# A change to a kernel

A Trainium2 kernel in raw Bass. Each change is traced through the code before it is run; then its result is given, and at the end why.

## The inputs

From the reference program:

~~~python
D_MODEL = 1024
BATCH = 1
SEQ = 1024
DEPTH = 1
D_MIX = D_MODEL
CONV_GROUPS = 4
CONV_WIDTH = D_MIX // 4
CONV_K = 3
SB_HEADS = 6
SB_HEAD_DIM = 64
SB_WIDTH = SB_HEADS * SB_HEAD_DIM
SB_BLOCK = 128
GLA_HEADS = 4
GLA_WIDTH = D_MIX - CONV_WIDTH - SB_WIDTH
GLA_DV = GLA_WIDTH // GLA_HEADS
GLA_DK = GLA_DV // 2
GLA_KEY_WIDTH = GLA_HEADS * GLA_DK
GLA_GATE_RANK = 16
GLA_GATE_NORM = 16.0
GLA_CHUNK = 64
PROJ_SIZES = (CONV_WIDTH, CONV_WIDTH, CONV_WIDTH,
              SB_WIDTH, SB_WIDTH, SB_WIDTH,
              GLA_KEY_WIDTH, GLA_KEY_WIDTH, GLA_WIDTH, GLA_WIDTH, GLA_GATE_RANK)
D_PROJ = 3 * CONV_WIDTH + 3 * SB_WIDTH + 2 * GLA_KEY_WIDTH + 2 * GLA_WIDTH + GLA_GATE_RANK
N_EXPERTS = 16
N_GROUPS = 4
EXPERTS_PER_GROUP = N_EXPERTS // N_GROUPS
TOP_K = 2
D_EXPERT = 512
ALPHA = (2 * DEPTH) ** 0.25
BETA = (8 * DEPTH) ** -0.25
LN_EPS = 1e-5
RMS_EPS = 1e-6
kernel_name = "hybrid_conv_sb_gla_grouped_moe_deepnorm"
_drawn_inputs = setup_inputs
def setup_inputs(seed: int = 0) -> dict:
    key = jax.random.key(seed)
    ks = jax.random.split(key, 20)
    f32 = jnp.float32
    nrm = lambda k, shape, s: jax.random.normal(k, shape, f32) * s
    x = nrm(ks[0], (BATCH, SEQ, D_MODEL), 1.0)
    w_in = nrm(ks[1], (DEPTH, D_MODEL, D_PROJ), D_MODEL ** -0.5)
    conv_w = nrm(ks[2], (DEPTH, CONV_K, CONV_WIDTH), CONV_K ** -0.5)
    conv_b = nrm(ks[3], (DEPTH, CONV_WIDTH), 0.01)
    gla_w_gate2 = nrm(ks[4], (DEPTH, GLA_GATE_RANK, GLA_KEY_WIDTH), GLA_GATE_RANK ** -0.5)
    gla_b_gate = nrm(ks[5], (DEPTH, GLA_KEY_WIDTH), 0.01)
    gla_norm_w = 1.0 + nrm(ks[6], (DEPTH, GLA_DV), 0.01)
    w_out = nrm(ks[7], (DEPTH, D_MIX, D_MODEL), D_MIX ** -0.5 * BETA)
    ln1_g = 1.0 + nrm(ks[8], (DEPTH, D_MODEL), 0.01)
    ln1_b = nrm(ks[9], (DEPTH, D_MODEL), 0.01)
    router_w = nrm(ks[10], (D_MODEL, N_EXPERTS), D_MODEL ** -0.5)
    router_bias = nrm(ks[11], (N_EXPERTS,), 0.01)
    w1 = nrm(ks[12], (DEPTH, N_EXPERTS, D_MODEL, D_EXPERT), D_MODEL ** -0.5)
    w3 = nrm(ks[13], (DEPTH, N_EXPERTS, D_MODEL, D_EXPERT), D_MODEL ** -0.5)
    w2 = nrm(ks[14], (DEPTH, N_EXPERTS, D_EXPERT, D_MODEL), D_EXPERT ** -0.5 * BETA)
    ln2_g = 1.0 + nrm(ks[15], (DEPTH, D_MODEL), 0.01)
    ln2_b = nrm(ks[16], (DEPTH, D_MODEL), 0.01)
    return {"x": x, "w_in": w_in, "conv_w": conv_w, "conv_b": conv_b,
            "gla_w_gate2": gla_w_gate2, "gla_b_gate": gla_b_gate, "gla_norm_w": gla_norm_w,
            "w_out": w_out, "ln1_g": ln1_g, "ln1_b": ln1_b,
            "router_w": router_w, "router_bias": router_bias,
            "w1": w1, "w3": w3, "w2": w2, "ln2_g": ln2_g, "ln2_b": ln2_b}
def setup_inputs(seed=0):
    import zlib
    import numpy as np
    out = dict(_drawn_inputs(seed))
    spreads = {}
    factors = {'conv_b': 6.544, 'gla_b_gate': 7.431, 'gla_norm_w': 5.377, 'ln2_g': 5.728, 'ln2_b': 5.715}
    for name, (base, spread) in spreads.items():
        noise = np.random.default_rng([zlib.crc32(name.encode()), seed]).standard_normal(out[name].shape)
        drawn = base * np.exp(spread * noise) if base else spread * noise
        out[name] = __import__('jax').numpy.asarray(drawn.astype(out[name].dtype))
    for name, factor in factors.items():
        out[name] = (out[name] * factor).astype(out[name].dtype)
    return out
~~~

## The kernel

This version passes the check below. Parts that the changes do not touch are left out, as marked.

~~~python
import math
import concourse.bass as bass
from concourse import mybir
from contextlib import ExitStack
F32, F32R, BF16 = mybir.dt.float32, mybir.dt.float32r, mybir.dt.bfloat16
I32, U32 = mybir.dt.int32, mybir.dt.uint32
ALU = mybir.AluOpType
ACT = mybir.ActivationFunctionType
AX = mybir.AxisListType
P = 128
D = 1024
T = 1024
NT = T // P
NK = D // P
CONV_W = D // 4
CONV_K = 3
SB_H, SB_D = 6, 64
SB_W = SB_H * SB_D
GLA_H, GLA_DV, GLA_DK, GLA_R, GLA_C = 4, 96, 48, 16, 64
GLA_W = GLA_H * GLA_DV
GLA_KW = GLA_H * GLA_DK
OFF = {}
# ... lines 23 to 27 left out
D_PROJ = _at
GATE_NORM = 16.0
CLAMP = 40.0
RMS_EPS = 1e-6
LN_EPS = 1e-5
ALPHA = 2 ** 0.25
NPAIR = SB_H // 2
T_FIRST = [("gq", 0), ("gk", 0), ("gq", 1), ("gk", 1), ("sq", 0), ("sk", 0)]
N_PIECES = ["g_v", "g_g", "sb_v"]
FILL = [("sq", 1), ("sk", 1), ("cc", 0), ("ch", 0), ("sq", 2), ("sk", 2), ("cb", 0), ("cc", 1), ("ch", 1), ("cb", 1)]
NCHUNK_T = len(T_FIRST)
CHUNK_N0 = NCHUNK_T
CHUNK_F0 = NCHUNK_T + 3 * len(N_PIECES)
NCHUNK = CHUNK_F0 + len(FILL)
SECOND = range(CHUNK_N0 + 3, CHUNK_N0 + 6)
# ... lines 43 to 45 left out
NFILL = FILL_F0 + 2 * len(FILL)
GG_FIRST, GG_LAST = FILL_N0 + NT, FILL_N0 + 2 * NT
UNITS = [(p, i, h) for p in range(NPAIR) for i in range(NT) for h in range(2)]
NU = len(UNITS)
HALVES = [0]
for _p, _i, _h in UNITS:
    HALVES.append(HALVES[-1] + (1 if _i < 4 else 2))
QUARTER = {}
# ... lines 54 to 60 left out
CONV_STEP = {}
# ... lines 62 to 67 left out
def ev_before(f):
    return f - max(0, min(f, GG_LAST) - GG_FIRST)
def gg_before(f):
    return max(0, min(f, GG_LAST) - GG_FIRST)
NE, NGRP = 16, 4
EPG = NE // NGRP
DE = 512
NF = DE // P
TW = 160
TR = TW - P
MAXPASS = -(-T // TW)
NROW = MAXPASS * NE * TW
NPIECE = 3 * NF
BIG = float(1 << 20)
def build(nc, I, out):
    ctx = ExitStack()
    with ctx:
        base = 16512
        def at(name, offset, shape, dt=F32):
            return nc.alloc_sbuf_tensor_at(name, shape, dt, offset=base + offset)
        def sem(name):
            return ctx.enter_context(nc.semaphore(name))
        K = 1024
# ... lines 91 to 105 left out
        R = 148 * K
# ... lines 107 to 117 left out
        E = at("E", R, [P, 2, T])
        SP = at("SP", R + 8 * K, [P, 2, T])
# ... lines 120 to 133 left out
        pp = [ctx.enter_context(nc.psum_tensor(f"bank{i}", [P, 512], F32)) for i in range(2)]
        pz = [ctx.enter_context(nc.psum_tensor(f"pz{i}", [P, 1024], F32)) for i in range(2)]
        pa_ = ctx.enter_context(nc.psum_tensor("bank6", [P, 512], F32))
        po = ctx.enter_context(nc.psum_tensor("bank7", [P, 512], F32))
# ... lines 138 to 153 left out
        SMALL = {F32: 4, U32: 4, I32: 4, BF16: 2}
        place = [R + 48 * K]
        def small(name, shape, dt=F32):
            place[0] += -place[0] % 32
            t = at(name, place[0], shape, dt)
            place[0] += math.prod(shape[1:]) * SMALL[dt]
            return t
# ... lines 161 to 175 left out
        oneb = small("oneb", [P, P], BF16)
        idxA = small("idxA", [P, 1], U32)
        idxB = small("idxB", [TR, 1], U32)
        cstat = small("cstat", [P, NT, 2, 6])
        cmv = small("cmv", [P, NT, 2])
        crs = small("crs", [P, NT, 2])
        M = 96 * K
        assert place[0] <= R + 53 * K
        rt = lambda n, o, s, dt=F32: at(n, M + o, s, dt)
        place[0] = M
        rs = small("rs", [P, NT, NE])
        rsel = small("rsel", [P, NT * NGRP, EPG])
        rpair = small("rpair", [P, NT * NGRP, 6])
# ... lines 189 to 192 left out
        rmask = small("rmask", [P, NT, NE])
# ... lines 194 to 196 left out
        rpos = small("rpos", [P, NT + 1, NE])
        rrow = small("rrow", [P, NT, NE])
        rtmp = small("rtmp", [P, NT, NE])
        rr12 = small("rr12", [P, 2, NT])
        rmax = small("rmax", [P, 1])
        rnp = small("rnp", [P, 1])
        er = at("er", R, [P, NPIECE, D])
        eh = at("eh", 0, [P, NPIECE, D], F32R)
        el = at("el", 48 * K, [P, NPIECE, D], F32R)
        xgA = rt("xgA", 6 * K, [P, D])
        xgB = rt("xgB", 10 * K, [TR, D])
        xT2 = rt("xT2", 14 * K, [P, NK, 2, TW], F32R)
        cross = rt("cross", 24 * K, [P, 2, 2, TW])
# ... lines 210 to 214 left out
        yB = rt("yB", 42 * K, [TR, D])
        yBl = rt("yBl", 46 * K, [TR, D])
        cy1 = at("cy1", 0, [P, NT, D])
        cy2 = at("cy2", 32 * K, [P, NT, D])
        cx = at("cx", R, [P, NT, D])
        lnq = at("lnq", R + 32 * K, [P, 2, D])
        x1_dram = nc.dram_tensor("x1_scratch", [T, D], F32).ap()
        y_dram = nc.dram_tensor("y_scratch", [NROW, D], F32).ap()
        idl_dram = nc.dram_tensor("slot_tokens", [NROW, 1], U32).ap()
        ob = [[pp[0][:, :], pp[1][:, :]], [pz[0][:, 0:512], pz[0][:, 512:1024]]]
        xb = [pa_[:, 0:2 * TW], po[:, 0:2 * TW]]
        names = ("xt_ps xt_hi xt_lo w_in0 w_in1 wg_in w_hi_ok w_lo_ok proj_ps proj_ev gg_ev "
                 "const_in const_ok gate_ps n_ok m_ok ge_ok gl_ok gsp_ok cs_ok gexp_ok gmul_ok dec_ok sc_ps kt_ps kteN_ok sT_ok "
                 "kv_ps st_ok o_ps gsq_ok gms_ok rstd_ok gy_ok gyT_ps gyT_ev gs_ok "
                 "z_ps zc_ok e_ok ln_ok sp_ok spm_ok sfx_ok arg_ok a_ok am_ok aT_ps aT_ev o_done o_ev conv_ok ggs_ok stored").split()
        names += [f"x_in{i}" for i in range(NT)]
        names += ("wo_in0 wo_in1 wo_in2 wo_in3 wo_hi_ok wo_lo_ok xr_in0 xr_in1 lnp_in mixh_ok mixl_ok ob_ps res_ok bn_ok lrs_ok x1_ok x1_st0 x1_st1 "
                  "x1t_ps x1t_ev lg_ps rexp_ok route_step mask_ok pos_ps route_ok tokc_ok idl_z idl_st0 idl_st1 idx_in pool_go zrow_ok y_zero xg_in "
                  "piece_done eh_ok el_ok cross_ok sum_ok sil_ok h_ok hh_ok hl_ok xtr_ps xTh_ok xTl_ok rowsA_ps yA0_ev yA1_ev yBl_ok yB_ev y_out "
                  "lnq_in c1_ok c2_ok cres_ok cbn_ok clr_ok cnb_ok cnorm_ok cout_ok cgain_ok clast_ok cfin_ok out_st").split()
        names += [f"e_in{p}" for p in range(NPIECE)]
        names += [f"{n}{i}" for n in ("cx_in", "cg_in") for i in range(NT)]
        S = {n: sem(n) for n in names}
        block = ctx.enter_context(nc.Block())
        hs = [0, 64]
        def w_cols(n):
            if n < CHUNK_F0:
                m = n - CHUNK_N0
                return OFF[N_PIECES[m // 3]] + P * (m % 3)
            kind, j = FILL[n - CHUNK_F0]
            return OFF[{"sq": "sb_q", "sk": "sb_k", "cc": "c_c", "ch": "c_h", "cb": "c_b"}[kind]] + P * j
        def slot_of(n):
            return (w_hi2, w_lo2, n - SECOND[0]) if n in SECOND else (w_hi, w_lo, n % 3)
        def raw_chunk(n):
            return w_rawg[:, n, :, :].rearrange("p k c -> p (k c)") if n < 4 else w_raw[:, n % 2, :]
# ... lines 250 to 253 left out
        def load_expert(sp, j, e, first=False):
            b = NE * j + e
            for p in range(NPIECE):
                if not first:
                    sp.wait_ge(S["el_ok"], NPIECE * b - NPIECE + p + 1)
                if p < 2 * NF:
                    src = (w1v, w3v)[p % 2][:, bass.ds(e, 1), :, (p // 2) * P:(p // 2 + 1) * P]
                    dst = er[:, p:p + 1, :].rearrange("p e (k f) -> p e k f", k=NK)
                else:
                    src = w2v[:, bass.ds(e, 1), p - 2 * NF, :]
                    dst = er[:, p:p + 1, :]
                sp.dma_start(dst, src).then_inc(S[f"e_in{p}"], 16)
        def passes_of(eng, one_pass):
            one_pass(0)
            eng.wait_ge(S["route_ok"], 3)
            n = eng.value_load(npi[0:1, 0:1], min_val=1, max_val=MAXPASS)
            with eng.If(n > 1):
                with eng.Fori(1, n) as j:
                    one_pass(j)
            return n
        def experts_of(eng, j, block):
            block(NE * j, True)
            with eng.Fori(1, NE - 1) as e:
                block(NE * j + e, True)
            block(NE * j + NE - 1, False)
        def first_block(b):
            return isinstance(b, int) and b == 0
        def norm_stats(dve, buf, s, src, n, done, i, read):
            dve.wait_ge(S[src], n)
            for h in range(2):
                dve.bn_stats(bns[:, h, :], buf[:, s, h * 512:h * 512 + 512]).then_inc(S[done], 1)
            dve.wait_ge(S[done], 4 * i + 2)
            dve.bn_aggr(bna[:, :], bns[:, :, :].rearrange("p a b -> p (a b)")).then_inc(S[done], 1)
            dve.wait_ge(S[done], 4 * i + 3)
            dve.tensor_scalar(rst[:, 0:1], bna[:, 1:2], LN_EPS, None, ALU.add).then_inc(S[done], 1)
        POOL_GAIN = [i for i in range(NT - 1) if i % 3 != 2]
        def gain_and_bias(pool, i):
            pool.wait_ge(S["lnq_in"], 32)
            if i in POOL_GAIN:
                pool.wait_ge(S["cnorm_ok"], i + 1)
                pool.tensor_tensor(cx[:, i, :], cx[:, i, :], lnq[:, 0, :], ALU.mult).then_inc(S["cgain_ok"], 1)
                pool.wait_ge(S["cgain_ok"], POOL_GAIN.index(i) + 1)
            else:
                pool.wait_ge(S["cout_ok"], i + 1 - sum(j <= i for j in POOL_GAIN))
            pool.tensor_tensor(cx[:, i, :], cx[:, i, :], lnq[:, 1, :], ALU.add).then_inc(S["cfin_ok"], 1)
        @block.sync
        def _(sp):
# ... lines 301 to 330 left out
            for i in range(NT):
# ... lines 332 to 334 left out
                if i == 1:
                    sp.wait_ge(S["o_ev"], NPAIR * NT)
                    sp.wait_ge(S["arg_ok"], NU)
                    sp.wait_ge(S["aT_ev"], HALVES[NU])
                    sp.wait_ge(S["conv_ok"], 10)
                    load_expert(sp, 0, 0, first=True)
                if i >= 1:
                    sp.wait_ge(S["x1_ok"], 3 * i)
                    sp.dma_start(x1_dram[(i - 1) * P:i * P, :], x1[:, (i - 1) % 2, :]).then_inc(S[f"x1_st{(i - 1) % 2}"], 16)
            sp.wait_ge(S["x1_ok"], 3 * NT)
            sp.dma_start(x1_dram[(NT - 1) * P:NT * P, :], x1[:, (NT - 1) % 2, :]).then_inc(S[f"x1_st{(NT - 1) % 2}"], 16)
            with sp.Fori(1, NE) as e:
                load_expert(sp, 0, e)
            sp.wait_ge(S["route_ok"], 3)
            npass = sp.value_load(npi[0:1, 0:1], min_val=1, max_val=MAXPASS)
            with sp.If(npass > 1):
                with sp.Fori(1, npass) as j:
                    with sp.Fori(0, NE) as e:
                        load_expert(sp, j, e)
            sp.wait_ge(S["el_ok"], npass * (NPIECE * NE))
            for i in range(NT):
                sp.dma_start(cx[:, i, :], x1_dram[i * P:(i + 1) * P, :]).then_inc(S[f"cx_in{i}"], 16)
            for a, name in enumerate(("ln2_g", "ln2_b")):
                sp.dma_start(lnq[:, a, :], I[name][0].partition_broadcast(P)).then_inc(S["lnq_in"], 16)
            for i in range(NT):
                if i < NT - 1:
                    sp.wait_ge(S["cfin_ok"], i + 1)
                else:
                    sp.wait_ge(S["clast_ok"], 1)
                sp.dma_start(out[0, i * P:(i + 1) * P, :], cx[:, i, :]).then_inc(S["out_st"], 16)
            sp.wait_ge(S["out_st"], 16 * NT)
        @block.gpsimd
        def _(pool):
# ... lines 368 to 383 left out
            for u, (p, i, h) in enumerate(UNITS):
                own = slice(i * P, (i + 1) * P)
                pool.wait_ge(S["sp_ok"], u + 1)
                pool.affine_select(SP[:, u % 2, own], SP[:, u % 2, own], [[-1, P]], ALU.is_gt, 0.0,
                                   base=0, channel_multiplier=1).then_inc(S["spm_ok"], 1)
                pool.wait_ge(S["a_ok"], u + 1)
                pool.affine_select(SP[:, u % 2, own], SP[:, u % 2, own], [[-1, P]], ALU.is_gt, 0.0,
                                   base=0, channel_multiplier=1).then_inc(S["am_ok"], 1)
            pool.wait_ge(S["aT_ev"], HALVES[NU])
            pool.memset(zidl[:, :], 0).then_inc(S["tokc_ok"], 1)
            pool.memset(trib[:, :], 1.0).then_inc(S["tokc_ok"], 1)
            pool.memset(oneb[:, :], 1.0).then_inc(S["tokc_ok"], 1)
            pool.iota(tok[:, :], [[P, NT]], base=0, channel_multiplier=1).then_inc(S["tokc_ok"], 1)
            pool.iota(ecol[:, :], [[TW, NE]], base=0, channel_multiplier=0, allow_small_or_imprecise_dtypes=True).then_inc(S["tokc_ok"], 1)
            pool.iota(rank0[:, :], [[-1, EPG]], base=EPG - 1, channel_multiplier=0, allow_small_or_imprecise_dtypes=True).then_inc(S["tokc_ok"], 1)
            pool.iota(passes[:, :], [[TW, MAXPASS - 1]], base=TW, channel_multiplier=0, allow_small_or_imprecise_dtypes=True).then_inc(S["tokc_ok"], 1)
            pool.wait_ge(S["tokc_ok"], 7)
            pool.affine_select(trib[:, :], trib[:, :], [[1, P]], ALU.is_gt, 0.0, base=0, channel_multiplier=-1).then_inc(S["tokc_ok"], 1)
            pool.dma_start(idl_dram.rearrange("(p c) o -> p (c o)", p=P), zidl[:, :]).then_inc(S["idl_z"], 16)
            pool.wait_ge(S["idl_z"], 16)
            def scatter(c):
                pool.wait_ge(S["route_ok"], 2 + c)
                for i in range(NT):
                    pool.indirect_dma_start(idl_dram, bass.IndirectOffsetOnAxis(rows_u[:, c, i:i + 1], 0), tok[:, i:i + 1], None,
                                            bounds_check=NROW - 1, oob_is_err=True).then_inc(S[f"idl_st{c}"], 16)
            scatter(0)
            for s in range(2):
                pool.wait_ge(S[f"x1_st{s}"], 16 * (NT // 2))
            pool.wait_ge(S["idl_st0"], 16 * NT)
            def gather(b):
                pool.dma_start(idxA[:, :], idl_dram[bass.ds(b * TW, P), :]).then_inc(S["idx_in"], 16)
                pool.dma_start(idxB[:, :], idl_dram[bass.ds(b * TW + P, TR), :]).then_inc(S["idx_in"], 16)
                pool.wait_ge(S["idx_in"], 32 * b + 32)
                pool.wait_ge(S["xtr_ps"], NF * b)
                pool.sem_inc(S["pool_go"], 1)
                pool.indirect_dma_start(xgA[:, :], None, x1_dram, bass.IndirectOffsetOnAxis(idxA[:, 0:1], 0)).then_inc(S["xg_in"], 16)
                pool.indirect_dma_start(xgB[:, :], None, x1_dram, bass.IndirectOffsetOnAxis(idxB[:, 0:1], 0)).then_inc(S["xg_in"], 16)
                pool.wait_ge(S["xg_in"], 32 * b + 32)
                pool.sem_inc(S["pool_go"], 1)
            def store(b):
                pool.wait_ge(S["yA0_ev"], b + 1)
                pool.wait_ge(S["yA1_ev"], b + 1)
                pool.dma_start(y_dram[bass.ds(b * TW, P), :], yA[:, :]).then_inc(S["y_out"], 16)
                pool.wait_ge(S["yB_ev"], 2 * b + 2)
                pool.dma_start(y_dram[bass.ds(b * TW + P, TR), :], yB[:, :]).then_inc(S["y_out"], 16)
            def pool_pass(j):
                gather(NE * j)
                if isinstance(j, int):
                    scatter(1)
                    pool.wait_ge(S["idl_st1"], 16 * NT)
                gather(NE * j + 1)
                with pool.Fori(2, NE) as e:
                    gather(NE * j + e)
                    store(NE * j + e - 2)
                store(NE * j + NE - 2)
                store(NE * j + NE - 1)
            pool_pass(0)
            npass = pool.value_load(npi[0:1, 0:1], min_val=1, max_val=MAXPASS)
            with pool.If(npass > 1):
                pool.memset(xgA[:, :], 0.0).then_inc(S["zrow_ok"], 1)
                pool.wait_ge(S["zrow_ok"], 1)
                with pool.Fori(NE * TW // P, NROW // P) as r:
                    pool.dma_start(y_dram[bass.ds(r * P, P), :], xgA[:, :]).then_inc(S["y_zero"], 16)
                pool.wait_ge(S["y_zero"], 16 * ((NROW - NE * TW) // P))
                with pool.Fori(1, npass) as j:
                    pool_pass(j)
            def token_rows(src):
                for i in range(NT):
                    for c, buf in ((0, cy1), (1, cy2)):
                        pool.indirect_dma_start(buf[:, i, :], None, src, bass.IndirectOffsetOnAxis(rows_u[:, c, i:i + 1], 0))\
                            .then_inc(S[f"cg_in{i}"], 16)
            pool.wait_ge(S["y_out"], npass * (32 * NE))
            pool.sem_inc(S["pool_go"], 1)
# ... lines 457 to 462 left out
        def mm3(pe, dst, k_first, k_last, lhs, rhs, ks):
            for k in ks:
                lh, ll = lhs(k)
                rh, rl = rhs(k)
                pe.matmul(dst, lh, rh, start=(k == k_first), stop=False)
                pe.matmul(dst, lh, rl, start=False, stop=False)
                last = pe.matmul(dst, ll, rh, start=False, stop=(k == k_last))
            return last
        def qk_of(p):
            return qk0 if p % 2 == 0 else qk1
        @block.tensor
        def _(pe):
            def wait_bank(f):
                if f >= 2:
                    if GG_FIRST <= f - 2 < GG_LAST:
                        pe.wait_ge(S["gg_ev"], gg_before(f - 1))
                    else:
                        pe.wait_ge(S["proj_ev"], ev_before(f - 1))
            def t_fill(n, f, half, ks):
                hi, lo, s = slot_of(n)
                ns = slice(half * 512, half * 512 + 512)
                if ks[0] == 0:
                    wait_bank(f)
                    if half == 0:
                        pe.wait_ge(S["w_lo_ok"], n + 1)
                last = mm3(pe, pp[f % 2][:, :], 0, NK - 1,
                           lambda k: (hi[:, s, k * P:(k + 1) * P], lo[:, s, k * P:(k + 1) * P]),
                           lambda k: (xT_hi[:, k, ns], xT_lo[:, k, ns]), ks)
                return last
            def t_piece(n, f0):
                for half in range(2):
                    last = t_fill(n, f0 + half, half, range(NK))
                    last.then_inc(S["proj_ps"], 1)
            def n_tile(m, t):
                f = FILL_N0 + NT * m + t
                wait_bank(f)
                if t == 0:
                    pe.wait_ge(S["w_lo_ok"], CHUNK_N0 + 3 * m + 3)
                ts = slice(t * P, (t + 1) * P)
                hi, lo, _ = slot_of(CHUNK_N0 + 3 * m)
                mm3(pe, pp[f % 2][:, 0:GLA_W], 0, NK - 1,
                    lambda k: (xT_hi[:, k, ts], xT_lo[:, k, ts]),
                    lambda k: (hi[:, :, k * P:(k + 1) * P], lo[:, :, k * P:(k + 1) * P]),
                    range(NK)).then_inc(S["proj_ps"], 1)
# ... lines 507 to 583 left out
            def z_of(u):
# ... lines 585 to 595 left out
                W = (i + 1) * P
# ... lines 597 to 600 left out
            def pv_of(u):
                p, i, h = UNITS[u]
                pe.wait_ge(S["aT_ev"], HALVES[u + 1])
                if h == 0 and u >= 2:
                    pe.wait_ge(S["o_ev"], (u // 2))
                for j in range(i + 1):
                    last = pe.matmul(po[64 * h:64 * h + 64, 0:P], sv[:, j, (2 * p + h) * SB_D:(2 * p + h + 1) * SB_D],
                                     aT[:, u % 2, j, :], start=(j == 0), stop=(j == i))
                last.then_inc(S["o_done"], 1)
            def t_of(u, half):
                p, i, h = UNITS[u]
                g = HALVES[u] + half
                if g >= 1:
                    pe.wait_ge(S["aT_ev"], g)
                if half == 0:
                    pe.wait_ge(S["am_ok"], u + 1)
                js = range(4 * half, min(i + 1, 4 * half + 4))
                for j in js:
                    last = pe.transpose(pa_[:, (j % 4) * P:(j % 4 + 1) * P], SP[:, u % 2, j * P:(j + 1) * P], ident[:, :])
                last.then_inc(S["aT_ps"], 1)
# ... lines 621 to 640 left out
            for i in range(NT + 2):
# ... lines 642 to 669 left out
                if i >= 2:
                    c = i - 2
                    if c == 0:
                        pe.wait_ge(S["lnp_in"], 16 * 4)
                    pe.wait_ge(S["x1t_ev"], c + 1)
                    for k in range(NK):
                        last = pe.matmul(pa_[:, c * NE:(c + 1) * NE], x1T[:, k, :], rw[:, k, :], start=(k == 0), stop=(k == NK - 1))
                    last.then_inc(S["lg_ps"], 1)
            pe.wait_ge(S["tokc_ok"], 8)
            pe.wait_ge(S["mask_ok"], 1)
            rk = po[:, 0:(NT + 1) * NE]
            pe.matmul(rk, zb[:, 0:P], zb[:, 0:(NT + 1) * NE], start=True, stop=False, skip_group_check=True)
            pe.matmul(po[:, 0:NT * NE], trib[:, :], rmb[:, :, :], start=False, stop=False, skip_group_check=True)
            for j in range(NT):
                last = pe.matmul(po[:, (j + 1) * NE:(NT + 1) * NE], oneb[:, :], rmb[:, j:j + 1, :].to_broadcast([P, NT - j, NE]),
                                 start=False, stop=(j == NT - 1), skip_group_check=True)
            last.then_inc(S["pos_ps"], 1)
            def x_transposes(b, rounds):
                pe.wait_ge(S["xg_in"], 32 * b + 32)
                for r in rounds:
                    if r >= 2:
                        pe.wait_ge(S["xTl_ok"], 4 * b + r - 1)
                    for dd in range(2):
                        d = 2 * r + dd
                        pe.transpose(xb[r % 2][:, dd * TW:dd * TW + P], xgA[:, d * P:(d + 1) * P], ident[:, :])
                        last = pe.transpose(xb[r % 2][:, dd * TW + P:(dd + 1) * TW], xgB[:, d * P:(d + 1) * P], ident[0:TR, 0:TR])
                    last.then_inc(S["xtr_ps"], 1)
            def pe_block(b, nxt):
                pe.wait_ge(S["xTl_ok"], 4 * b + 4)
# ... lines 699 to 738 left out
            def pe_pass(j):
                x_transposes(NE * j, range(4))
                experts_of(pe, j, pe_block)
            passes_of(pe, pe_pass)
        def last_fill(n):
            if n < CHUNK_N0:
                return 2 * n + 2
            if n < CHUNK_F0:
                return FILL_N0 + NT * ((n - CHUNK_N0) // 3 + 1)
            return FILL_F0 + 2 * (n - CHUNK_F0) + 2
        def wait_raw(eng, n):
            if n < 4:
                eng.wait_ge(S["wg_in"], 16 * 9)
            else:
                eng.wait_ge(S[f"w_in{n % 2}"], 16 * ((n - 4) // 2 + 1))
        @block.scalar
        def _(act):
# ... lines 756 to 769 left out
            def split_hi(n):
                wait_raw(act, n)
                before = n - 6 if CHUNK_N0 + 6 <= n < CHUNK_N0 + 9 else n - 3
                if n >= 3 and n not in SECOND:
                    act.wait_ge(S["proj_ps"], last_fill(before))
                hi, _, s = slot_of(n)
                act.activation(hi[:, s, :], raw_chunk(n), ACT.Copy).then_inc(S["w_hi_ok"], 1)
            def evac(f, dst, scale=1.0, cols=512):
                act.wait_ge(S["proj_ps"], f + 1)
                act.activation(dst, pp[f % 2][:, 0:cols], ACT.Copy, scale=scale).then_inc(S["proj_ev"], 1)
# ... lines 780 to 846 left out
            def softplus_of(u):
                W = (UNITS[u][1] + 1) * P
                act.wait_ge(S["zc_ok"], u + 1)
                act.activation(E[:, u % 2, 0:W], E[:, u % 2, 0:W], ACT.Exp).then_inc(S["e_ok"], 1)
                act.wait_ge(S["e_ok"], u + 1)
                act.activation(E[:, u % 2, 0:W], E[:, u % 2, 0:W], ACT.Ln, bias=1.0).then_inc(S["ln_ok"], 1)
            def weights_of(u):
                W = (UNITS[u][1] + 1) * P
                act.wait_ge(S["arg_ok"], u + 1)
                act.activation(SP[:, u % 2, 0:W], SP[:, u % 2, 0:W], ACT.Exp).then_inc(S["a_ok"], 1)
            def weights_out(u, half):
                i = UNITS[u][1]
                lo, hi = 4 * half, min(i + 1, 4 * half + 4)
                act.wait_ge(S["aT_ps"], HALVES[u] + half + 1)
                if half == 0 and u >= 2:
                    act.wait_ge(S["o_done"], u - 1)
                act.activation(aT[:, u % 2, lo:hi, :], pa_[:, 0:(hi - lo) * P].rearrange("p (j t) -> p j t", t=P),
                               ACT.Copy).then_inc(S["aT_ev"], 1)
            def evac_fill(f):
                kind, j = FILL[f // 2]
                hsl = slice((f % 2) * 512, (f % 2) * 512 + 512)
                if kind in ("sq", "sk"):
                    dst = qk_of(j)[:, 0 if kind == "sq" else 1, hsl]
                    if j == 2:
                        act.wait_ge(S["z_ps"], 2 * NT)
                else:
                    dst = conv_in[:, {"cc": 0, "ch": 1, "cb": 2}[kind], hsl]
                    if j == 1:
                        act.wait_ge(S["conv_ok"], 5 if kind == "cb" else 4)
                evac(FILL_F0 + f, dst, SB_D ** -0.5 if kind == "sq" else 1.0)
            def split_wo_hi(k):
                if k == 0:
                    act.wait_ge(S["proj_ps"], NFILL)
                act.wait_ge(S[f"wo_in{k % 4}"], 16 * (k // 4 + 1))
                act.activation(wo_hi[:, k, :], wo_raw[k % 4], ACT.Copy).then_inc(S["wo_hi_ok"], 1)
# ... lines 882 to 904 left out
            def mix_hi(i):
                if i == 0:
                    act.wait_ge(S["conv_ok"], 10)
                    act.wait_ge(S["gyT_ev"], NT)
                act.wait_ge(S["o_ev"], 2 * NT + i + 1)
                if i >= 2:
                    act.wait_ge(S["ob_ps"], 2 * (i - 1))
                act.activation(mixh[:, i % 2, :, :], mix[:, :, i * P:(i + 1) * P], ACT.Copy).then_inc(S["mixh_ok"], 1)
# ... lines 913 to 937 left out
            def piece_hi(b, p):
                act.wait_ge(S[f"e_in{p}"], 16 * b + 16)
                if not (isinstance(b, int) and b == 0):
                    act.wait_ge(S["piece_done"], NPIECE * b - NPIECE + p + 1)
                act.activation(eh[:, p, :], er[:, p, :], ACT.Copy).then_inc(S["eh_ok"], 1)
            def x_hi(b, rounds=range(4)):
                for r in rounds:
                    act.wait_ge(S["xtr_ps"], 4 * b + r + 1)
                    act.activation(xT2[:, 2 * r:2 * r + 2, 0, :], xb[r % 2].rearrange("p (d t) -> p d t", d=2), ACT.Copy).then_inc(S["xTh_ok"], 1)
# ... lines 947 to 979 left out
            def act_pass(j):
                b0 = NE * j
                if isinstance(j, int):
                    act.wait_ge(S["ob_ps"], 2 * NT)
                    act.wait_ge(S["res_ok"], 2 * NT)
                for p in range(NPIECE):
                    piece_hi(b0, p)
                    if p == 5:
                        x_hi(b0)
                experts_of(act, j, act_block)
# ... lines 990 to 1005 left out
        def _(dve):
            def split_lo(n):
                dve.wait_ge(S["w_hi_ok"], n + 1)
                hi, lo, s = slot_of(n)
                dve.tensor_tensor(lo[:, s, :], raw_chunk(n), hi[:, s, :].bitcast(F32), ALU.subtract)\
                    .then_inc(S["w_lo_ok"], 1)
# ... lines 1012 to 1098 left out
            def clamp_of(u):
                W = (UNITS[u][1] + 1) * P
                dve.wait_ge(S["z_ps"], u + 1)
                dve.tensor_scalar(E[:, u % 2, 0:W], pz[u % 2][:, 0:W], CLAMP, None, ALU.min).then_inc(S["zc_ok"], 1)
# ... lines 1103 to 1120 left out
            def softplus_max(u):
                W = (UNITS[u][1] + 1) * P
                dve.wait_ge(S["ln_ok"], u + 1)
                if u >= 2:
                    dve.wait_ge(S["aT_ps"], HALVES[u - 1])
                dve.tensor_tensor(SP[:, u % 2, 0:W], pz[u % 2][:, 0:W], E[:, u % 2, 0:W], ALU.max).then_inc(S["sp_ok"], 1)
            def arg_of(u):
                W = (UNITS[u][1] + 1) * P
                dve.wait_ge(S["spm_ok"], u + 1)
                dve.tensor_tensor_scan(E[:, u % 2, 0:W][:, ::-1], SP[:, u % 2, 0:W][:, ::-1], SP[:, u % 2, 0:W][:, ::-1], 0.0,
                                       ALU.add, ALU.max).then_inc(S["sfx_ok"], 1)
                dve.wait_ge(S["sfx_ok"], u + 1)
                dve.tensor_tensor(SP[:, u % 2, 0:W], pz[u % 2][:, 0:W], E[:, u % 2, 0:W], ALU.subtract).then_inc(S["arg_ok"], 1)
            def split_wo_lo(k):
                dve.wait_ge(S["wo_hi_ok"], k + 1)
                dve.tensor_tensor(wo_lo[:, k, :], wo_raw[k % 4], wo_hi[:, k, :].bitcast(F32), ALU.subtract).then_inc(S["wo_lo_ok"], 1)
# ... lines 1137 to 1155 left out
            def mix_lo(i):
                dve.wait_ge(S["mixh_ok"], i + 1)
                dve.tensor_tensor(mixl[:, i % 2, :, :], mix[:, :, i * P:(i + 1) * P], mixh[:, i % 2, :, :].bitcast(F32), ALU.subtract)\
                    .then_inc(S["mixl_ok"], 1)
# ... lines 1160 to 1162 left out
            for i in range(NT):
# ... lines 1164 to 1167 left out
                if i >= 2:
                    dve.wait_ge(S[f"x1_st{s}"], 16 * (i // 2))
                    dve.wait_ge(S["x1t_ps"], i - 1)
                for half in range(2):
                    hsl = slice(half * 512, half * 512 + 512)
                    dve.wait_ge(S["ob_ps"], 2 * i + half + 1)
                    dve.scalar_tensor_tensor(x1[:, s, hsl], xres[:, s, hsl], ALPHA, ob[s][half], ALU.mult, ALU.add).then_inc(S["res_ok"], 1)
                norm_stats(dve, x1, s, "res_ok", 2 * i + 2, "bn_ok", i, "lrs_ok")
                dve.wait_ge(S["lrs_ok"], 2 * i + 2)
                dve.tensor_scalar(x1[:, s, :], x1[:, s, :], bna[:, 0:1], rst[:, 1:2], ALU.subtract, ALU.mult).then_inc(S["x1_ok"], 1)
                if i == 0:
                    dve.wait_ge(S["lnp_in"], 16 * 4)
# ... lines 1180 to 1183 left out
            def link(ins):
                step[0] += 1
                ins.then_inc(S["route_step"], 1)
                dve.wait_ge(S["route_step"], step[0])
            def grp(t_):
                return t_[:, :, :].rearrange("p i (g j) -> p (i g) j", j=EPG)
            bc = lambda t_, n: t_.unsqueeze(1).to_broadcast([P, n, t_.shape[-1]])
            dve.wait_ge(S["rexp_ok"], 1)
            dve.wait_ge(S["tokc_ok"], 8)
            dve.wait_ge(S["mixl_ok"], NT)
            link(dve.tensor_scalar(rs[:, :, :], rs[:, :, :], 1.0, None, ALU.add))
            link(dve.reciprocal(rs[:, :, :], rs[:, :, :]))
            link(dve.tensor_tensor(rsel[:, :, :].rearrange("p (i g) j -> p i (g j)", g=NGRP), rs[:, :, :], bc(rb[:, :], NT), ALU.add))
            dve.tensor_tensor(rpair[:, :, 0:3], rsel[:, :, 0:3], rsel[:, :, 1:4], ALU.add).then_inc(S["route_step"], 1)
            dve.tensor_tensor(rpair[:, :, 3:5], rsel[:, :, 0:2], rsel[:, :, 2:4], ALU.add).then_inc(S["route_step"], 1)
            step[0] += 2
            link(dve.tensor_tensor(rpair[:, :, 5:6], rsel[:, :, 0:1], rsel[:, :, 3:4], ALU.add))
            link(dve.tensor_reduce(rgs[:, :, :].rearrange("p i g -> p (i g)"), rpair[:, :, :], AX.X, ALU.max))
            def ranks(v, r, n):
                link(dve.tensor_copy(r, bc(rank0[:, :], n)))
                for d in range(1, EPG):
                    m = EPG - d
                    ge = rge[:, 0:n, 0:m]
                    link(dve.tensor_tensor(ge, v[:, :, 0:m], v[:, :, d:EPG], ALU.is_ge))
                    link(dve.tensor_tensor(r[:, :, d:EPG], r[:, :, d:EPG], ge, ALU.add))
                    link(dve.tensor_tensor(r[:, :, 0:m], r[:, :, 0:m], ge, ALU.subtract))
# ... lines 1210 to 1212 left out
            link(dve.scalar_tensor_tensor(grp(rmask), rek[:, :, :], 2.0,
                                          rgk[:, :, :].rearrange("p i g -> p (i g)").unsqueeze(2).to_broadcast([P, NT * NGRP, EPG]),
                                          ALU.is_lt, ALU.mult))
            dve.tensor_copy(rmb[:, :, :], rmask[:, :, :]).then_inc(S["mask_ok"], 1)
            link(dve.tensor_tensor(rgate[:, :, :], rs[:, :, :], rmask[:, :, :], ALU.mult))
            link(dve.tensor_reduce(rden[:, :], rgate[:, :, :], AX.X, ALU.add))
            link(dve.reciprocal(rden[:, :], rden[:, :]))
            link(dve.tensor_tensor(rgate[:, :, :], rgate[:, :, :], rden[:, :].unsqueeze(2).to_broadcast([P, NT, NE]), ALU.mult))
            dve.wait_ge(S["pos_ps"], 1)
            link(dve.tensor_copy(rpos[:, :, :], po[:, 0:(NT + 1) * NE].rearrange("p (i e) -> p i e", e=NE)))
            link(dve.tensor_reduce(rmax[:, :], rpos[:, NT, :], AX.X, ALU.max))
            link(dve.tensor_scalar(pcmp[:, :], passes[:, :], rmax[:, 0:1], None, ALU.is_lt))
            link(dve.tensor_reduce(rnp[:, :], pcmp[:, :], AX.X, ALU.add))
            dve.tensor_scalar(npi[:, :], rnp[:, :], 1.0, None, ALU.add).then_inc(S["route_ok"], 1)
            link(dve.tensor_scalar(rtmp[:, :, :], rpos[:, 0:NT, :], float(TW), None, ALU.is_ge))
            for j in range(2, MAXPASS):
                link(dve.scalar_tensor_tensor(rtmp[:, :, :], rpos[:, 0:NT, :], float(j * TW), rtmp[:, :, :], ALU.is_ge, ALU.add))
# ... lines 1230 to 1233 left out
            link(dve.tensor_scalar(rr12[:, 0, :], rr12[:, 0, :], BIG, None, ALU.add))
            dve.tensor_copy(rows_u[:, 0, :], rr12[:, 0, :]).then_inc(S["route_ok"], 1)
            link(dve.scalar_tensor_tensor(rtmp[:, :, :], rrow[:, :, :], 1.0, rmask[:, :, :], ALU.add, ALU.mult))
            link(dve.tensor_reduce(rr12[:, 1, :], rtmp[:, :, :], AX.X, ALU.max))
            link(dve.tensor_scalar(rr12[:, 1, :], rr12[:, 1, :], -1.0, None, ALU.add))
            dve.tensor_copy(rows_u[:, 1, :], rr12[:, 1, :]).then_inc(S["route_ok"], 1)
            for c in range(2):
                link(dve.tensor_tensor(rtmp[:, :, :], rrow[:, :, :], rr12[:, c, :].unsqueeze(2).to_broadcast([P, NT, NE]), ALU.is_equal))
                link(dve.tensor_tensor(rtmp[:, :, :], rtmp[:, :, :], rgate[:, :, :], ALU.mult))
                link(dve.tensor_reduce(g12[:, c, :], rtmp[:, :, :], AX.X, ALU.add))
            def piece_lo(b, p):
                dve.wait_ge(S["eh_ok"], NPIECE * b + p + 1)
                dve.tensor_tensor(el[:, p, :], er[:, p, :], eh[:, p, :].bitcast(F32), ALU.subtract).then_inc(S["el_ok"], 1)
            def x_lo(b, rounds=range(4)):
                for r in rounds:
                    dve.wait_ge(S["xTh_ok"], 4 * b + r + 1)
                    dve.tensor_tensor(xT2[:, 2 * r:2 * r + 2, 1, :], xb[r % 2].rearrange("p (d t) -> p d t", d=2),
                                      xT2[:, 2 * r:2 * r + 2, 0, :].bitcast(F32), ALU.subtract).then_inc(S["xTl_ok"], 1)
            def dve_block(b, nxt):
# ... lines 1253 to 1273 left out
                if not first_block(b):
                    dve.wait_ge(S["y_out"], 32 * b)
                dve.tensor_copy(yA[:, 0:512], pp[0][:, :]).then_inc(S["yA0_ev"], 1)
                if nxt:
                    for p in range(2 * NF, NPIECE - 1):
# ... lines 1279 to 1285 left out
            def dve_pass(j):
                b0 = NE * j
                for p in range(NPIECE):
                    piece_lo(b0, p)
                    if p == 5:
                        x_lo(b0)
                experts_of(dve, j, dve_block)
            passes_of(dve, dve_pass)
            for i in range(NT + 1):
                if i >= 1:
                    c = i - 1
                    dve.wait_ge(S["clr_ok"], 2 * c + 2)
                    dve.scalar_tensor_tensor(crs[:, c, 1:2], cmv[:, c, 0:1], -1.0, crs[:, c, 0:1], ALU.mult, ALU.mult).then_inc(S["cnb_ok"], 1)
                if i < NT:
                    dve.wait_ge(S["c1_ok"], i + 1)
                    dve.scalar_tensor_tensor(cy1[:, i, :], cy2[:, i, :], g12[:, 1, i:i + 1], cy1[:, i, :], ALU.mult, ALU.add).then_inc(S["c2_ok"], 1)
                    dve.wait_ge(S["c2_ok"], i + 1)
                    dve.wait_ge(S[f"cx_in{i}"], 16)
                    dve.scalar_tensor_tensor(cx[:, i, :], cx[:, i, :], ALPHA, cy1[:, i, :], ALU.mult, ALU.add).then_inc(S["cres_ok"], 1)
                    dve.wait_ge(S["cres_ok"], i + 1)
                    for h in range(2):
                        dve.bn_stats(cstat[:, i, h, :], cx[:, i, h * 512:h * 512 + 512]).then_inc(S["cbn_ok"], 1)
                if i >= 1:
                    if c == 0:
                        dve.wait_ge(S["lnq_in"], 32)
                    dve.wait_ge(S["cnorm_ok"], c + 1)
                    if c not in POOL_GAIN:
                        dve.tensor_tensor(cx[:, c, :], cx[:, c, :], lnq[:, 0, :], ALU.mult).then_inc(S["cout_ok"], 1)
                    if c == NT - 1:
                        dve.wait_ge(S["cout_ok"], NT - len(POOL_GAIN))
                        dve.tensor_tensor(cx[:, c, :], cx[:, c, :], lnq[:, 1, :], ALU.add).then_inc(S["clast_ok"], 1)
                if i < NT:
                    dve.wait_ge(S["cbn_ok"], 4 * i + 2)
                    dve.bn_aggr(cmv[:, i, :], cstat[:, i, :, :].rearrange("p a b -> p (a b)")).then_inc(S["cbn_ok"], 1)
                    dve.wait_ge(S["cbn_ok"], 4 * i + 3)
                    dve.tensor_scalar(cmv[:, i, 1:2], cmv[:, i, 1:2], LN_EPS, None, ALU.add).then_inc(S["cbn_ok"], 1)
_INS = ["x", "w_in", "conv_w", "conv_b", "gla_w_gate2", "gla_b_gate", "gla_norm_w", "w_out", "ln1_g", "ln1_b",
        "router_w", "router_bias", "w1", "w3", "w2", "ln2_g", "ln2_b"]
def kernel(**inputs):
# ... lines 1325 to 1329 left out
    for name in _INS:
        a = np.ascontiguousarray(inputs[name])
        arrays[f"in_{name}_dram"] = a
        aps[name] = nc.dram_tensor(f"in_{name}_dram", a.shape, mybir.dt.from_np(a.dtype), kind="ExternalInput").ap()
    out = nc.dram_tensor("out_0_dram", (1, T, D), F32, kind="ExternalOutput").ap()
# ... lines 1335 to 1338 left out
~~~

## The check

Each version is built for the chip and then run in the instruction-level simulator with its race detector on. The run must end, and the outputs must be finite and agree with the reference within bounds. A version can fail by a data race, a semaphore race, a deadlock, NaN or inf, wrong values, a read of memory that it has not written, or a refusal by the build. The simulator fills memory that was never written with NaN and refuses most reads of bytes that still belong to an earlier tile. The race detector takes semaphore waits and drains, with what follows from them, as order. Queue order serves between TensorE's matmuls and transposes, except in the row-tile case below; on another engine it does not order a compute instruction's write after an earlier compute instruction's read, whatever the distance. It also counts as data races, when nothing orders them, two engines on one PSUM bank and 32-partition quadrant, reads included; two matmuls from different row tiles of one tiling mode into one bank and quadrant; and two Pool instructions in which different Q7 cores both read or both write the same 16 partitions, the cores being counted from each operand's start partition. A wait on an engine's compute instruction covers its earlier compute instructions. Most reads of SBUF or PSUM bytes last written under another tensor's name are refused, padding included.

## Change 1, to the kernel above

~~~diff
--- before.py
+++ after.py
@@ -179,6 +179,13 @@
         cstat = small("cstat", [P, NT, 2, 6])
         cmv = small("cmv", [P, NT, 2])
         crs = small("crs", [P, NT, 2])
+        slot1 = small("slot1", [P, TW])
+        idf = small("idf", [P, 2, NT])
+        idb = small("idb", [P, 2, NT], BF16)
+        skey = small("skey", [P, 2, NT])
+        sids = small("sids", [P, 4])
+        firstA = small("firstA", [P, 2], U32)
+        firstB = small("firstB", [TR, 2], U32)
         M = 96 * K
         assert place[0] <= R + 53 * K
         rt = lambda n, o, s, dt=F32: at(n, M + o, s, dt)
@@ -200,6 +207,7 @@
         rr12 = small("rr12", [P, 2, NT])
         rmax = small("rmax", [P, 1])
         rnp = small("rnp", [P, 1])
+        oneh = rt("oneh", 24 * K, [P, 2, NT, TW], BF16)
         er = at("er", R, [P, NPIECE, D])
         eh = at("eh", 0, [P, NPIECE, D], F32R)
         el = at("el", 48 * K, [P, NPIECE, D], F32R)
@@ -218,6 +226,7 @@
         cy2 = at("cy2", 32 * K, [P, NT, D])
         cx = at("cx", R, [P, NT, D])
         lnq = at("lnq", R + 32 * K, [P, 2, D])
+        sids_bank = [[pp[0][:, 0:2], pp[1][:, 0:2]], [pz[0][:, 0:2], pz[0][:, 512:514]]]
         x1_dram = nc.dram_tensor("x1_scratch", [T, D], F32).ap()
         y_dram = nc.dram_tensor("y_scratch", [NROW, D], F32).ap()
         idl_dram = nc.dram_tensor("slot_tokens", [NROW, 1], U32).ap()
@@ -226,14 +235,14 @@
         names = ("xt_ps xt_hi xt_lo w_in0 w_in1 wg_in w_hi_ok w_lo_ok proj_ps proj_ev gg_ev "
                  "const_in const_ok gate_ps n_ok m_ok ge_ok gl_ok gsp_ok cs_ok gexp_ok gmul_ok dec_ok sc_ps kt_ps kteN_ok sT_ok "
                  "kv_ps st_ok o_ps gsq_ok gms_ok rstd_ok gy_ok gyT_ps gyT_ev gs_ok "
-                 "z_ps zc_ok e_ok ln_ok sp_ok spm_ok sfx_ok arg_ok a_ok am_ok aT_ps aT_ev o_done o_ev conv_ok ggs_ok stored").split()
+                 "z_ps zc_ok e_ok ln_ok sp_ok spm_ok sfx_ok arg_ok a_ok am_ok aT_ps aT_ev o_done o_ev conv_ok ggs_ok").split()
         names += [f"x_in{i}" for i in range(NT)]
         names += ("wo_in0 wo_in1 wo_in2 wo_in3 wo_hi_ok wo_lo_ok xr_in0 xr_in1 lnp_in mixh_ok mixl_ok ob_ps res_ok bn_ok lrs_ok x1_ok x1_st0 x1_st1 "
-                  "x1t_ps x1t_ev lg_ps rexp_ok route_step mask_ok pos_ps route_ok tokc_ok idl_z idl_st0 idl_st1 idx_in pool_go zrow_ok y_zero xg_in "
+                  "x1t_ps x1t_ev lg_ps rexp_ok route_step mask_ok pos_ps route_ok tokc_ok idb_ok skey_ok oneh_ok sids_ps sids_ok first_ok idl_z idl_st0 idl_st1 idx_in pool_go zrow_ok y_zero xg_in "
                   "piece_done eh_ok el_ok cross_ok sum_ok sil_ok h_ok hh_ok hl_ok xtr_ps xTh_ok xTl_ok rowsA_ps yA0_ev yA1_ev yBl_ok yB_ev y_out "
-                  "lnq_in c1_ok c2_ok cres_ok cbn_ok clr_ok cnb_ok cnorm_ok cout_ok cgain_ok clast_ok cfin_ok out_st").split()
+                  "cx_in lnq_in c1_ok c2_ok cres_ok cbn_ok clr_ok cnb_ok cnorm_ok cout_ok cgain_ok clast_ok cfin_ok out_st").split()
         names += [f"e_in{p}" for p in range(NPIECE)]
-        names += [f"{n}{i}" for n in ("cx_in", "cg_in") for i in range(NT)]
+        names += [f"{n}{i}" for n in ("cg_in",) for i in range(NT)]
         S = {n: sem(n) for n in names}
         block = ctx.enter_context(nc.Block())
         hs = [0, 64]
@@ -353,7 +362,7 @@
                         load_expert(sp, j, e)
             sp.wait_ge(S["el_ok"], npass * (NPIECE * NE))
             for i in range(NT):
-                sp.dma_start(cx[:, i, :], x1_dram[i * P:(i + 1) * P, :]).then_inc(S[f"cx_in{i}"], 16)
+                sp.dma_start(cx[:, i, :], x1_dram[i * P:(i + 1) * P, :]).then_inc(S["cx_in"], 16)
             for a, name in enumerate(("ln2_g", "ln2_b")):
                 sp.dma_start(lnq[:, a, :], I[name][0].partition_broadcast(P)).then_inc(S["lnq_in"], 16)
             for i in range(NT):
@@ -397,7 +406,10 @@
             pool.iota(ecol[:, :], [[TW, NE]], base=0, channel_multiplier=0, allow_small_or_imprecise_dtypes=True).then_inc(S["tokc_ok"], 1)
             pool.iota(rank0[:, :], [[-1, EPG]], base=EPG - 1, channel_multiplier=0, allow_small_or_imprecise_dtypes=True).then_inc(S["tokc_ok"], 1)
             pool.iota(passes[:, :], [[TW, MAXPASS - 1]], base=TW, channel_multiplier=0, allow_small_or_imprecise_dtypes=True).then_inc(S["tokc_ok"], 1)
-            pool.wait_ge(S["tokc_ok"], 7)
+            pool.iota(slot1[:, :], [[1, TW]], base=1, channel_multiplier=0, allow_small_or_imprecise_dtypes=True).then_inc(S["tokc_ok"], 1)
+            pool.iota(idf[:, 0, :], [[0, NT]], base=0, channel_multiplier=1, allow_small_or_imprecise_dtypes=True).then_inc(S["tokc_ok"], 1)
+            pool.iota(idf[:, 1, :], [[1, NT]], base=0, channel_multiplier=0, allow_small_or_imprecise_dtypes=True).then_inc(S["tokc_ok"], 1)
+            pool.wait_ge(S["tokc_ok"], 10)
             pool.affine_select(trib[:, :], trib[:, :], [[1, P]], ALU.is_gt, 0.0, base=0, channel_multiplier=-1).then_inc(S["tokc_ok"], 1)
             pool.dma_start(idl_dram.rearrange("(p c) o -> p (c o)", p=P), zidl[:, :]).then_inc(S["idl_z"], 16)
             pool.wait_ge(S["idl_z"], 16)
@@ -406,14 +418,22 @@
                 for i in range(NT):
                     pool.indirect_dma_start(idl_dram, bass.IndirectOffsetOnAxis(rows_u[:, c, i:i + 1], 0), tok[:, i:i + 1], None,
                                             bounds_check=NROW - 1, oob_is_err=True).then_inc(S[f"idl_st{c}"], 16)
-            scatter(0)
             for s in range(2):
                 pool.wait_ge(S[f"x1_st{s}"], 16 * (NT // 2))
-            pool.wait_ge(S["idl_st0"], 16 * NT)
+            for b in range(2):
+                pool.wait_ge(S["first_ok"], 2 * b + 2)
+                if b:
+                    pool.wait_ge(S["xtr_ps"], NF * b)
+                for buf, ids in ((xgA, firstA), (xgB, firstB)):
+                    pool.indirect_dma_start(buf[:, :], None, x1_dram, bass.IndirectOffsetOnAxis(ids[:, b:b + 1], 0)).then_inc(S["xg_in"], 16)
+            for c in range(2):
+                scatter(c)
+            for c in range(2):
+                pool.wait_ge(S[f"idl_st{c}"], 16 * NT)
             def gather(b):
                 pool.dma_start(idxA[:, :], idl_dram[bass.ds(b * TW, P), :]).then_inc(S["idx_in"], 16)
                 pool.dma_start(idxB[:, :], idl_dram[bass.ds(b * TW + P, TR), :]).then_inc(S["idx_in"], 16)
-                pool.wait_ge(S["idx_in"], 32 * b + 32)
+                pool.wait_ge(S["idx_in"], 32 * b - 32)
                 pool.wait_ge(S["xtr_ps"], NF * b)
                 pool.sem_inc(S["pool_go"], 1)
                 pool.indirect_dma_start(xgA[:, :], None, x1_dram, bass.IndirectOffsetOnAxis(idxA[:, 0:1], 0)).then_inc(S["xg_in"], 16)
@@ -427,11 +447,9 @@
                 pool.wait_ge(S["yB_ev"], 2 * b + 2)
                 pool.dma_start(y_dram[bass.ds(b * TW + P, TR), :], yB[:, :]).then_inc(S["y_out"], 16)
             def pool_pass(j):
-                gather(NE * j)
-                if isinstance(j, int):
-                    scatter(1)
-                    pool.wait_ge(S["idl_st1"], 16 * NT)
-                gather(NE * j + 1)
+                if not isinstance(j, int):
+                    gather(NE * j)
+                    gather(NE * j + 1)
                 with pool.Fori(2, NE) as e:
                     gather(NE * j + e)
                     store(NE * j + e - 2)
@@ -675,7 +693,7 @@
                     for k in range(NK):
                         last = pe.matmul(pa_[:, c * NE:(c + 1) * NE], x1T[:, k, :], rw[:, k, :], start=(k == 0), stop=(k == NK - 1))
                     last.then_inc(S["lg_ps"], 1)
-            pe.wait_ge(S["tokc_ok"], 8)
+            pe.wait_ge(S["tokc_ok"], 11)
             pe.wait_ge(S["mask_ok"], 1)
             rk = po[:, 0:(NT + 1) * NE]
             pe.matmul(rk, zb[:, 0:P], zb[:, 0:(NT + 1) * NE], start=True, stop=False, skip_group_check=True)
@@ -684,6 +702,14 @@
                 last = pe.matmul(po[:, (j + 1) * NE:(NT + 1) * NE], oneb[:, :], rmb[:, j:j + 1, :].to_broadcast([P, NT - j, NE]),
                                  start=False, stop=(j == NT - 1), skip_group_check=True)
             last.then_inc(S["pos_ps"], 1)
+            pe.wait_ge(S["idb_ok"], 1)
+            for b in range(2):
+                pe.wait_ge(S["oneh_ok"], b + 1)
+                for bank, rows in zip(sids_bank[b], (slice(0, P), slice(P, TW))):
+                    for i in range(NT):
+                        last = pe.matmul(bank[0:rows.stop - rows.start, :], oneh[:, b, i, rows], idb[:, :, i],
+                                         start=(i == 0), stop=(i == NT - 1), skip_group_check=True)
+                last.then_inc(S["sids_ps"], 1)
             def x_transposes(b, rounds):
                 pe.wait_ge(S["xg_in"], 32 * b + 32)
                 for r in rounds:
@@ -1189,8 +1215,9 @@
                 return t_[:, :, :].rearrange("p i (g j) -> p (i g) j", j=EPG)
             bc = lambda t_, n: t_.unsqueeze(1).to_broadcast([P, n, t_.shape[-1]])
             dve.wait_ge(S["rexp_ok"], 1)
-            dve.wait_ge(S["tokc_ok"], 8)
+            dve.wait_ge(S["tokc_ok"], 11)
             dve.wait_ge(S["mixl_ok"], NT)
+            dve.tensor_copy(idb[:, :, :], idf[:, :, :]).then_inc(S["idb_ok"], 1)
             link(dve.tensor_scalar(rs[:, :, :], rs[:, :, :], 1.0, None, ALU.add))
             link(dve.reciprocal(rs[:, :, :], rs[:, :, :]))
             link(dve.tensor_tensor(rsel[:, :, :].rearrange("p (i g) j -> p i (g j)", g=NGRP), rs[:, :, :], bc(rb[:, :], NT), ALU.add))
@@ -1220,6 +1247,19 @@
             link(dve.tensor_tensor(rgate[:, :, :], rgate[:, :, :], rden[:, :].unsqueeze(2).to_broadcast([P, NT, NE]), ALU.mult))
             dve.wait_ge(S["pos_ps"], 1)
             link(dve.tensor_copy(rpos[:, :, :], po[:, 0:(NT + 1) * NE].rearrange("p (i e) -> p i e", e=NE)))
+            for b in range(2):
+                dve.scalar_tensor_tensor(skey[:, b, :], rpos[:, 0:NT, b], 1.0, rmask[:, :, b], ALU.add, ALU.mult).then_inc(S["skey_ok"], 1)
+            for b in range(2):
+                dve.wait_ge(S["skey_ok"], b + 1)
+                dve.tensor_tensor(oneh[:, b, :, :], slot1[:, :].unsqueeze(1).to_broadcast([P, NT, TW]),
+                                  skey[:, b, :].unsqueeze(2).to_broadcast([P, NT, TW]), ALU.is_equal).then_inc(S["oneh_ok"], 1)
+            for b in range(2):
+                dve.wait_ge(S["sids_ps"], b + 1)
+                for c, (bank, n, ids) in enumerate(((sids_bank[b][0], P, firstA), (sids_bank[b][1], TR, firstB))):
+                    dve.tensor_copy(sids[0:n, 2 * b + c:2 * b + c + 1], bank[0:n, 0:1]).then_inc(S["sids_ok"], 1)
+                    dve.wait_ge(S["sids_ok"], 2 * b + c + 1)
+                    dve.scalar_tensor_tensor(ids[:, b:b + 1], bank[0:n, 1:2], float(P), sids[0:n, 2 * b + c:2 * b + c + 1],
+                                             ALU.mult, ALU.add).then_inc(S["first_ok"], 1)
             link(dve.tensor_reduce(rmax[:, :], rpos[:, NT, :], AX.X, ALU.max))
             link(dve.tensor_scalar(pcmp[:, :], passes[:, :], rmax[:, 0:1], None, ALU.is_lt))
             link(dve.tensor_reduce(rnp[:, :], pcmp[:, :], AX.X, ALU.add))
@@ -1300,7 +1340,7 @@
                     dve.wait_ge(S["c1_ok"], i + 1)
                     dve.scalar_tensor_tensor(cy1[:, i, :], cy2[:, i, :], g12[:, 1, i:i + 1], cy1[:, i, :], ALU.mult, ALU.add).then_inc(S["c2_ok"], 1)
                     dve.wait_ge(S["c2_ok"], i + 1)
-                    dve.wait_ge(S[f"cx_in{i}"], 16)
+                    dve.wait_ge(S["cx_in"], 16 * NT)
                     dve.scalar_tensor_tensor(cx[:, i, :], cx[:, i, :], ALPHA, cy1[:, i, :], ALU.mult, ALU.add).then_inc(S["cres_ok"], 1)
                     dve.wait_ge(S["cres_ok"], i + 1)
                     for h in range(2):
~~~

### Trace

1. The hunks, in order.
 - Small tensors slot1, idf, idb, skey, sids, firstA and firstB are added below R+53K.
 - `oneh` (BF16) is placed at M+24K.
 - `sids_bank` names columns in pp[0], pp[1] and both banks of pz[0].
 - Semaphores: `stored` and cx_in0..7 go; idb_ok, skey_ok, oneh_ok, sids_ps, sids_ok, first_ok and cx_in come.
 - SP increments the single cx_in.
 - Pool gets three iotas, and its tokc_ok wait becomes 10.
 - Pool gathers blocks 0 and 1 by firstA/firstB, then runs both scatters. The idx_in wait becomes 32b-32, and pool_pass(0) skips its two gathers.
 - PE waits tokc_ok 11 and runs the sids matmuls.
 - DVE waits tokc_ok 11, writes idb, then skey, oneh, sids and ids.
 - DVE waits cx_in for 16*NT.

2. Space. Added bytes with 32-byte alignment: 640+64+32+64+32+32+8 = 872 at most, plus padding before the first. Visible neighbours are modest: oneb 256, cstat 384, cmv 64, crs 64, idxA and idxB 32 each. Lines 161 to 175 are left out, so the 5 KiB total cannot be formed. `oneh` takes 2*8*160*2 = 5120 bytes, M+24K to M+29K. xT2 takes 8*2*160*4 = 10240 bytes from M+14K and ends exactly at M+24K, so the two do not touch. `cross` and an unseen tensor of lines 210 to 214 share bytes with oneh.

3. Semaphore total. Nine are removed and seven added, so the count falls by two. A use of `stored` in a left-out line would stop the build; none is printed.

4. tokc_ok. Pool: zidl, trib, oneb = 3; tok, ecol, rank0, passes = 7; slot1, idf twice = 10; affine_select = 11. The inner wait for 10 is met before the affine_select, and PE and DVE wait for 11. All three new iotas start at partition 0, so each Q7 core keeps its own 16 partitions.

5. Are the values right? idf[:,0,:] = p (pattern step 0, multiplier 1) and idf[:,1,:] = i. In bf16, 0..127 and 0..7 are exact. skey = (rpos+1)*rmask, so an unchosen token has 0 and never matches slot1 = 1..160. `trib` keeps column > partition, so rpos is the exclusive rank: the first token of expert 0 has key 1 and hits slot 0. A token of rank 160 has key 161 and matches nothing, as belongs to a later pass. The matmul gives out[slot,:] = sum of oneh*(p, i), and `bank[0:n, 1:2], float(P)` makes 128*i + p, which is `tok`. An empty slot gives token 0, the same as the zero fill of idl_dram. Blocks 0 and 1 of pass 0 are experts 0 and 1, which matches `rpos[:, 0:NT, b]`.

6. Operand legality. The matmul stationary is oneh[:, b, i, rows], [128,128] then [128,32], unit step bf16; moving is idb[:, :, i], [128,2] with step 8; output is fp32 PSUM of two columns from partition 0. The DVE scalar_tensor_tensor has one PSUM input, one SBUF input and a U32 output in SBUF. Pool touches no PSUM. firstB[:, b:b+1] is [32,1], the shape idxB has.

7. PSUM bits. Each bank's group begins `start=(i == 0)`, which per the Trainium skill's PSUM page clears the written bits of that 2 KiB bank over the quadrants written; i = 1..7 then add. The four groups lie in four different banks: pz[0] columns 0 and 512 are 2 KiB apart. No group clears another's bits.

8. Do the banks collide? Before: `ob` in the same banks is read by DVE for res_ok, earlier in DVE order than mask_ok, for which PE waits. During: DVE reads pp[0] and pp[1] after sids_ps 1 while PE may write pz[0], other banks. After: pe_block begins `pe.wait_ge(S["xTl_ok"], 4 * b + 4)`, and DVE reaches x_lo only after the sids reads. x_transposes(0) writes only pa_ and po. Is po still being read as ranks? Its xg_in 32 now comes from gathers behind first_ok 2, after the linked copy to rpos. The logits in pa_ precede rexp_ok, for which DVE waited. The bank suspicion has no pair left in the printed code.

9. DVE counts. skey_ok goes 1, 2, waits 1 and 2; oneh_ok 1, 2 against PE's waits 1 and 2. sids_ok: for (b,c) = (0,0),(0,1),(1,0),(1,1) waits are 1,2,3,4, each after its own copy. first_ok reaches 2 and 4; Pool waits 2 and 4. Each same-engine write then read has a semaphore wait, and rpos and rmask were linked.

10. Pool gathers. b=0: wait x1_st0 and x1_st1 at 64 each, first_ok 2, issue two DMAs, xg_in to 32. b=1: wait first_ok 4 and xtr_ps 4. Can b=1 increments meet PE's wait for 32? PE makes xtr_ps 4 only after waiting xg_in 32, so both b=0 DMAs had landed and been transposed. The same chain makes the overwrite of xgA and xgB safe without a Pool wait on xg_in. gather(2) waits xtr_ps 8, which PE reaches only after xg_in 64; its own wait is 96, the count it makes.

11. idx_in. gather(2) is the first: increments 32, wait 32*2-32 = 32. gather(9): eighth, 256 = 288-32. gather(15): 14 gathers, 448 = 480-32. In a second pass gather(16) is the fifteenth: 480 = 512-32. The formula holds, and each set is waited for before the next is issued.

12. Scatters. Scatter(1) may now be in flight with scatter(0). Rows of c=0 and c=1 are the two different slots of each token, and every slot belongs to one token; no DRAM row is written twice. Zero fill was waited for by idl_z. Both idl_st semaphores are waited for at 128 before gather(2) reads the list. The removed waits are thus replaced, and route_ok 3 still precedes Pool's value_load of npi.

13. Deadlock? Pool sits at xtr_ps 4; PE needs xTl_ok from DVE and xTh_ok from ACT. DVE needs sids_ps, which PE issues before x_transposes, and then the route steps, none of which wait on a scatter. Block 1 on DVE waits y_out 32 from store(0), after gather(2), which needs xtr_ps 8 from PE's block 0 transposes, in the left-out part. That order (gather 2, then store 0) is unchanged. pool_go gets four fewer increments; no printed line waits on it.

14. oneh's bytes. Afterwards: `cross` and the h buffers are written from block 0 results, behind later PE instructions, hence behind the sids reads. Beforehand: DVE writes oneh after pos_ps, which covers all PE reads of the projection; ACT had reached rexp_ok. The remaining candidate is an SP store from x1, if x1 lies at M+24K, since DVE does not wait for the last x1_st. The address of x1 is in left-out lines 138 to 153, and no printed line puts it there. xgA and xgB are written after the x1_st waits, as before.

15. cx_in. Eight DMAs share one semaphore, but the only value waited for is 128, the full sum. The Trainium skill's DMA page warns that partial counts over shared semaphores prove nothing; the full total does prove that all landed.

16. Weighing. Counts, banks, indices and orders close on printed lines. The riskiest new access is the DVE write of oneh at M+24K, ordered against PE and ACT by `dve.wait_ge(S["pos_ps"], 1)` and rexp_ok, with only an unseen placement of x1 and the small-area total open. The forecast is a pass.

Verdict before the run: it passes the check (chance of passing: 82 in 100).

### Result

The version passed the check.

## Why change 1 passed

A near version failed with a data race:

~~~text
PsumBankConflict: PSUM bank conflict (core 0): PE WRITE(bank0) and the earlier DVE READ(bank0) both use PSUM bank 0, partitions 0-31, and nothing orders them: the earlier instruction is DVE instruction #528 and engine PE is only synchronized with DVE instructions through #527.
Prior Instruction I-8715 : DVE TensorCopy wait:S[sids_ps]>=1 out=[dt.float32@sids_125_set:[[4, 128], [1, 1]]] in=[dt.float32@bank0_set:[[512, 128], [1, 1]]]  update:S[sids_ok]++1
[cut]
~~~

From that version to this one:

~~~diff
--- before.py
+++ after.py
@@ -227,4 +227,5 @@
         cx = at("cx", R, [P, NT, D])
         lnq = at("lnq", R + 32 * K, [P, 2, D])
+        sids_bank = [[pp[0][:, 0:2], pp[1][:, 0:2]], [pz[0][:, 0:2], pz[0][:, 512:514]]]
         x1_dram = nc.dram_tensor("x1_scratch", [T, D], F32).ap()
         y_dram = nc.dram_tensor("y_scratch", [NROW, D], F32).ap()
@@ -705,7 +706,7 @@
             for b in range(2):
                 pe.wait_ge(S["oneh_ok"], b + 1)
-                for bank, rows in ((pp[0], slice(0, P)), (pp[1], slice(P, TW))):
+                for bank, rows in zip(sids_bank[b], (slice(0, P), slice(P, TW))):
                     for i in range(NT):
-                        last = pe.matmul(bank[0:rows.stop - rows.start, 2 * b:2 * b + 2], oneh[:, b, i, rows], idb[:, :, i],
+                        last = pe.matmul(bank[0:rows.stop - rows.start, :], oneh[:, b, i, rows], idb[:, :, i],
                                          start=(i == 0), stop=(i == NT - 1), skip_group_check=True)
                 last.then_inc(S["sids_ps"], 1)
@@ -1255,8 +1256,8 @@
             for b in range(2):
                 dve.wait_ge(S["sids_ps"], b + 1)
-                for c, (bank, n, ids) in enumerate(((pp[0], P, firstA), (pp[1], TR, firstB))):
-                    dve.tensor_copy(sids[0:n, 2 * b + c:2 * b + c + 1], bank[0:n, 2 * b:2 * b + 1]).then_inc(S["sids_ok"], 1)
+                for c, (bank, n, ids) in enumerate(((sids_bank[b][0], P, firstA), (sids_bank[b][1], TR, firstB))):
+                    dve.tensor_copy(sids[0:n, 2 * b + c:2 * b + c + 1], bank[0:n, 0:1]).then_inc(S["sids_ok"], 1)
                     dve.wait_ge(S["sids_ok"], 2 * b + c + 1)
-                    dve.scalar_tensor_tensor(ids[:, b:b + 1], bank[0:n, 2 * b + 1:2 * b + 2], float(P), sids[0:n, 2 * b + c:2 * b + c + 1],
+                    dve.scalar_tensor_tensor(ids[:, b:b + 1], bank[0:n, 1:2], float(P), sids[0:n, 2 * b + c:2 * b + c + 1],
                                              ALU.mult, ALU.add).then_inc(S["first_ok"], 1)
             link(dve.tensor_reduce(rmax[:, :], rpos[:, NT, :], AX.X, ALU.max))
~~~

The easiest place to break is the overlap between PE's second group of slot sums and DVE's reads of the first. PE enters its b = 1 trip after only `pe.wait_ge(S["oneh_ok"], b + 1)`, and DVE gives both `oneh_ok` increments before it reads any sum. So PE can write for b = 1 while DVE reads the results of b = 0.

In this version `sids_bank = [[pp[0][:, 0:2], pp[1][:, 0:2]], [pz[0][:, 0:2], pz[0][:, 512:514]]]` gives the second trip two other banks. DVE touches those only after `dve.wait_ge(S["sids_ps"], b + 1)` with b = 1.

The near version used `pp[0]` and `pp[1]` in both trips and separated them only by columns `2 * b:2 * b + 2`. Its message names the `TensorCopy` from bank0 that waits for `sids_ps` >= 1, DVE instruction #528. PE was synchronized through #527, likely the second `oneh_ok` write. The message does not name the PE instruction, likely a b = 1 matmul.

The message reports the conflict by bank and partitions 0-31, and the Trainium skill's PSUM page gives the deciding rule: two engines must be ordered by bank and 32-partition quadrant, and disjoint columns do not help.

The later reuse by expert blocks is held back by `pe.wait_ge(S["xTl_ok"], 4 * b + 4)`, which DVE satisfies after all its reads.

On a chip. No chip run of this version is shown, and a pass in the simulator leaves that open.

The trace in hindsight. The forecast was right. Step 8 decided it: it paired DVE's reads of `pp[0]` and `pp[1]` after `sids_ps` 1 with PE's possible writes to `pz[0]` and found different banks, which is exactly the difference from the near version. Steps 9 to 13 close the counts that replace the moved waits. Step 2 left the small-area total open and step 14 left the address of x1 open, both in left-out lines; the pass settles both for the build and the simulator. Step 13 relied in part on the left-out block code for the order of block 0 transposes.

To carry over. When a short loop lets PE fill PSUM for the next trip while another engine reads the last one, check that the trips use different banks or different 32-partition quadrants, or that PE waits for the read. Disjoint columns of one bank and quadrant give no protection.
